# A change to a kernel

A Trainium2 kernel in raw Bass for eight cores. Each change is traced through the code before it is run; then its result is given, and at the end why.

## The inputs

From the reference program:

~~~python
D_MODEL = 1024
BATCH = 1
SEQ = 512
DEPTH = 1
RMS_EPS = 1e-6
N_MOD = 6
POOL_WINDOWS = (2, 4, 8, 16)
POOL_WIDTH = D_MODEL // 2
POOL_GROUP = POOL_WIDTH // len(POOL_WINDOWS)
MLA_HEADS = 8
QK_NOPE = D_MODEL // 16
QK_ROPE = D_MODEL // 32
V_HEAD = D_MODEL // 16
Q_LORA = D_MODEL // 4
KV_LORA = D_MODEL // 8
ROPE_THETA = 10000.0
Q_BLOCK = 128
MLA_WIDTH = MLA_HEADS * V_HEAD
IN_WIDTH = POOL_WIDTH + Q_LORA + KV_LORA + QK_ROPE + 2 * D_MODEL
PEER_HEADS = 8
PEER_KEYS = 128
PEER_EXPERTS = PEER_KEYS * PEER_KEYS
PEER_QUERY = 256
PEER_TOPK = 16
PEER_CHUNK = 128
kernel_name = "hybrid_pool_mla_peer_block"
_drawn_inputs = setup_inputs
def setup_inputs(seed: int = 0) -> dict:
    key = jax.random.key(seed)
    ks = jax.random.split(key, 24)
    L, D = DEPTH, D_MODEL
    def nrm(k, shape, scale):
        return jax.random.normal(k, shape, jnp.float32) * scale
    def gain(k, shape):
        return 1.0 + nrm(k, shape, 0.01)
    return {
        "x": nrm(ks[0], (BATCH, SEQ, D), 1.0),
        "c": nrm(ks[1], (BATCH, D), 1.0),
        "w_ada": nrm(ks[2], (L, D, N_MOD * D), 0.5 * D ** -0.5),
        "b_ada": nrm(ks[3], (L, N_MOD * D), 0.01),
        "g_pre1": gain(ks[4], (L, D)),
        "g_post1": gain(ks[5], (L, D)),
        "w_in": nrm(ks[6], (L, D, IN_WIDTH), D ** -0.5),
        "w_pool_group": nrm(ks[7], (L, len(POOL_WINDOWS), POOL_GROUP, POOL_GROUP), POOL_GROUP ** -0.5),
        "pool_scale": 1.0 + nrm(ks[8], (L, POOL_WIDTH), 0.1),
        "w_pool_o": nrm(ks[9], (L, POOL_WIDTH, D), POOL_WIDTH ** -0.5),
        "g_q_lat": gain(ks[10], (L, Q_LORA)),
        "w_q_up": nrm(ks[11], (L, Q_LORA, MLA_HEADS * (QK_NOPE + QK_ROPE)), Q_LORA ** -0.5),
        "g_kv_lat": gain(ks[12], (L, KV_LORA)),
        "w_kv_up": nrm(ks[13], (L, KV_LORA, MLA_HEADS * (QK_NOPE + V_HEAD)), KV_LORA ** -0.5),
        "w_mla_o": nrm(ks[14], (L, MLA_WIDTH, D), MLA_WIDTH ** -0.5),
        "w_out": nrm(ks[15], (L, D, D), D ** -0.5),
        "g_pre2": gain(ks[16], (L, D)),
        "g_post2": gain(ks[17], (L, D)),
        "w_query": nrm(ks[18], (L, D, PEER_HEADS * PEER_QUERY), D ** -0.5),
        "sub_keys1": nrm(ks[19], (L, PEER_HEADS, PEER_KEYS, PEER_QUERY // 2), (PEER_QUERY // 2) ** -0.5),
        "sub_keys2": nrm(ks[20], (L, PEER_HEADS, PEER_KEYS, PEER_QUERY // 2), (PEER_QUERY // 2) ** -0.5),
        "expert_u": nrm(ks[21], (L, PEER_EXPERTS, D), D ** -0.5),
        "expert_v": nrm(ks[22], (L, PEER_EXPERTS, D), 0.1),
    }
def setup_inputs(seed=0):
    import zlib
    import numpy as np
    out = dict(_drawn_inputs(seed))
    spreads = {}
    factors = {'g_pre1': 3.284, 'g_post1': 3.279, 'g_q_lat': 8.0, 'g_kv_lat': 6.67, 'g_post2': 8.0}
    for name, (base, spread) in spreads.items():
        noise = np.random.default_rng([zlib.crc32(name.encode()), seed]).standard_normal(out[name].shape)
        drawn = base * np.exp(spread * noise) if base else spread * noise
        out[name] = __import__('jax').numpy.asarray(drawn.astype(out[name].dtype))
    for name, factor in factors.items():
        out[name] = (out[name] * factor).astype(out[name].dtype)
    return out
~~~

## The kernel

This version passes the check below. Parts that the changes do not touch are left out, as marked.

~~~python
from contextlib import ExitStack
import concourse.bass as bass
from concourse import mybir
F32 = mybir.dt.float32
U32 = mybir.dt.uint32
ALU = mybir.AluOpType
ACT = mybir.ActivationFunctionType
AX_X = mybir.AxisListType.X
CORES = 8
P = 128
SEQ, D = 512, 1024
TOK = SEQ // CORES
ND = D // P
HALF = 512
POOL_G = 4
PAST = 16
WIN = PAST + TOK
Q_LORA, KV_LORA, ROPE = 256, 128, 32
KVR = KV_LORA + ROPE
LATW = KVR + Q_LORA
HEADS, NOPE, VH = 8, 64, 64
QK = NOPE + ROPE
PAIRS = HEADS // 2
KCH = SEQ // P
SM_SCALE = float(QK) ** -0.5
EPS = 1e-6
RH, TOPK, KEYS = 8, 16, 128
RPAIRS = RH // 2
SLOTS = RPAIRS * TOPK
NEG = -3.0e38
KH = 2
W_POOL = 0
W_GATE = W_POOL + KH
W_PO = W_GATE + 2 * 2 * KH
W_MO = W_PO + 2
W_OUT = W_MO + 2
W_QUERY = W_OUT + 2 * KH
N_W = W_QUERY + RPAIRS * KH
RING = 8
BLOCK = 4 * HALF
GAP = 128
SHIFT1, SCALE1, GATE1, SHIFT2, SCALE2, GATE2 = range(6)
CHUNKS = [(SCALE1, 0), (SHIFT1, 0), (SCALE1, 1), (SHIFT1, 1)]
CHUNKS += [(vec, half) for vec in (GATE1, SHIFT2, SCALE2, GATE2) for half in range(2)]
N_A = KH * len(CHUNKS)
A_ROWS = KH * 4
A_LAST = N_A - 2 * KH
STREAM = [("A", i) for i in range(A_ROWS)] + [("W", 0), ("W", 1)]
X_AFTER = (("A", 0), ("A", 3))
LAT_AFTER = (("A", 3), ("A", 5))
TABLES_AFTER = ("A", A_ROWS - 1)
# ... lines 52 to 58 left out
PLACE = {block: j for j, block in enumerate(STREAM)}
assert len(PLACE) == N_W + N_A
GAINS = (GATE1, SCALE2, GATE2)
ROWS_BANK = (4, 5, 4, 6)
GAIN_BANK = (7, None, 5, 1)
Q_AT = 192
NB = 8
TAIL = 3
FULL = SLOTS - TAIL
TAIL_ORDER = ((0, 0), (1, 0), (0, 1), (2, 0), (1, 1), (2, 1))
BUSY = 6
TAB = {}
TABW = 0
# ... lines 72 to 75 left out
KEEPW = 2 * P + TOPK
ROWW = SEQ + 3 * D
LATE_ADA = (6, 9, 12, 15)
assert len(LATE_ADA) == N_A - A_LAST
NWD = 4
def build(nc, xa_in, cg_in, b_ada, wstream, lat_w, tab_in, k_upT, row_in, keys, expert_uv, out):
    base = (nc.sbuf_base + 31) // 32 * 32
    ctx = ExitStack()
    with ctx:
        def sem(name):
            return ctx.enter_context(nc.semaphore(name))
        def at(name, kb, shape, dt=F32):
            return nc.alloc_sbuf_tensor_at(name, shape, dt, offset=base + int(kb * 1024))
        bank = [ctx.enter_context(nc.psum_tensor(f"bank{i}", [P, HALF], F32)) for i in range(8)]
# ... lines 90 to 140 left out
        SSZ, SSH, SSY, SPARE = 0, 1, 2, 3
        ring = at("ring", 101, [P, RING, 4, HALF])
        mod = at("mod", 165, [P, 6, D])
        sg = at("sg", 165, [P, 2, HALF])
# ... lines 145 to 150 left out
        ident = keep[:, 0:P]
        fold = keep[:, P:2 * P]
        iota = keep[:, 2 * P:KEEPW]
# ... lines 154 to 161 left out
        top_if = at("top_if", 74, [P, 2, TOPK])
        best_v = at("best_v", 74.125, [P, TOPK])
        best_c = at("best_c", 74.1875, [P, TOPK], U32)
        best_ab = at("best_ab", 74.25, [P, 2, TOPK], U32)
        best_abf = at("best_abf", 74.375, [P, 2, TOPK])
        picks = at("picks", 74.5, [P, 2, TOPK])
# ... lines 168 to 170 left out
        eidx = at("eidx", 75, [P, RPAIRS, TOPK], U32)
# ... lines 172 to 180 left out
        cand = at("cand", 96.5, [P, 2, TOPK, TOPK])
        qrow = at("qrow", 98.5, [P, 2 * KEYS])
        cand2 = at("cand2", 99.5, [P, TOPK * TOPK])
# ... lines 184 to 193 left out
        s_wused = sem("weight_block_used")
# ... lines 195 to 278 left out
        s_sc = sem("scores_ready")
        s_eidx = sem("experts_picked")
        s_bv = sem("picks_shifted")
        s_ge = sem("picks_exp")
# ... lines 283 to 292 left out
        s_chain = sem("dve_chain")
        halves = [slice(c * HALF, (c + 1) * HALF) for c in range(2)]
        tiles = [slice(e * TOK, (e + 1) * TOK) for e in range(2)]
        block = ctx.enter_context(nc.Block())
        def ring_ready(kind, b):
            j = PLACE[kind, b]
            return s_ring[j % RING], 16 * (j // RING + 1)
        def ring_slot(kind, b):
            return PLACE[kind, b] % RING
        def multiplied(b):
            return s_wused, b + 1
        @block.sync
        def _(sp):
            for j, (kind, b) in enumerate(STREAM):
                if j >= RING:
                    k0, b0 = STREAM[j - RING]
                    sp.wait_ge(s_ada if k0 == "A" else s_wused, b0 + 1)
                sp.dma_start(ring[:, j % RING, :, :], wstream[j, :, 0:BLOCK].rearrange("p (k n) -> p k n", k=4)
                             ).then_inc(s_ring[j % RING], 16)
                if (kind, b) in X_AFTER:
                    i = X_AFTER.index((kind, b))
                    c = (slice(0, 1), slice(1, KCH))[i]
                    sp.dma_start(xa[:, c, :, :], xa_in[:, c, :, :]).then_inc(s_x[i], 16)
                if (kind, b) in LAT_AFTER:
                    i = LAT_AFTER.index((kind, b))
                    k = slice(4 * i, 4 * i + 4)
                    sp.dma_start(latw[:, k, :], lat_w[:, k, :]).then_inc(s_lat_w[i], 16)
                if (kind, b) == TABLES_AFTER:
# ... lines 321 to 324 left out
                    sp.wait_ge(s_ctxp, 1)
                    sp.dma_start(key_sb[:], keys).then_inc(s_keys, 16)
            sp.wait_ge(s_fin, 1)
            sp.dma_start(out[:, 0:HALF // 2], h[:, 0:HALF // 2]).then_inc(s_out[0], 16)
            sp.wait_ge(s_out[0], 16)
            sp.wait_ge(s_out[1], 16)
        @block.gpsimd
        def _(pool):
            nc.gpsimd.memset(ones[:], 1.0).then_inc(s_ones, 1)
            pool.wait_ge(s_ones, 1)
            nc.gpsimd.affine_select(out=ident, in_=ones[:], pattern=[[-1, P]], compare_op=ALU.is_equal, fill=0.0, base=0,
                                    channel_multiplier=1).then_inc(s_ident, 1)
            nc.gpsimd.memset(mod[:, 2:6, :], 0.0).then_inc(s_zero_r, 1)
            nc.gpsimd.memset(eps[:], EPS).then_inc(s_eps, 1)
            pool.wait_ge(s_ident, 1)
            for e in range(2):
                nc.gpsimd.tensor_tensor(fold[:, tiles[e]], ident[:, tiles[0]], ident[:, tiles[1]], ALU.add).then_inc(s_fold, 1)
            nc.gpsimd.iota(iota, pattern=[[1, TOPK]], base=0, channel_multiplier=0, allow_small_or_imprecise_dtypes=True
                           ).then_inc(s_fold, 1)
            for k in range(1, 4):
                pool.wait_ge(s_sqx, k + 1)
                if k >= 2:
                    pool.wait_ge(s_sqs, k - 1)
                nc.gpsimd.tensor_tensor(sqx[:, 0, :], sqx[:, 0, :], sqx[:, k, :], ALU.add).then_inc(s_sqs, 1)
            for half in range(2):
                pool.wait_ge(s_modc, 2 * half + 2)
                for k in range(4 * half, 4 * half + 4):
                    nc.gpsimd.tensor_copy(shift_bc[:, k, :], mcol[:, 1, k:k + 1].to_broadcast([P, P])).then_inc(s_sbc, 1)
                if half == 0:
                    pool.wait_ge(s_sqd, 1)
                    pool.wait_ge(s_sqs, 3)
                    nc.gpsimd.tensor_tensor(sqx[:, 0, :], sqx[:, 0, :], sqx[:, 4, :], ALU.add).then_inc(s_sqs, 1)
            pool.wait_ge(s_tab, 16)
            pool.wait_ge(s_kvp, KCH)
            for i in range(2):
                nc.gpsimd.tensor_copy(wr[:, :, :, i * ROPE:(i + 1) * ROPE], wq[:, :, :, NOPE:QK]).then_inc(s_wr, 1)
            for n in range(FULL):
                p, k = divmod(n, TOPK)
                if k == 0:
                    pool.wait_ge(s_eidx, p + 1)
                if n >= NB:
                    pool.wait_ge(s_y, n - NB + 1)
                index = bass.IndirectOffsetOnAxis(ap=eidx[:, p, k:k + 1], axis=0)
                nc.gpsimd.indirect_dma_start(raw[:, n % NB].rearrange("p a d -> p (a d)"), None, expert_uv, index
                                             ).then_inc(s_got[n % NB], 16)
            pool.wait_ge(s_eidx, RPAIRS + 1)
            half_rows = expert_uv.rearrange("e (i d) -> (e i) d", i=2)
            for t, i in TAIL_ORDER:
                n = FULL + t
                if i == 0:
                    pool.wait_ge(s_y, n - NB + 1)
                index = bass.IndirectOffsetOnAxis(ap=last_idx[:, i, t:t + 1], axis=0)
                nc.gpsimd.indirect_dma_start(raw[:, n % NB, i, :], None, half_rows, index).then_inc(s_last[t][i], 16)
        @block.scalar
        def _(act):
            a = nc.scalar
            a.dma_start(cg_rows[:], cg_in).then_inc(s_c, 16)
            act.wait_ge(s_zero_c, 1)
            a.dma_start(mod[0:1, 0:2, :], b_ada[0:2, :].unsqueeze(0)).then_inc(s_bias, 16)
            act.wait_ge(s_csm, 1)
            a.activation(csm[:, 2, :], csm[:, 0, :], ACT.Sigmoid).then_inc(s_sig_c, 1)
            act.wait_ge(s_zero_r, 1)
            a.dma_start(mod[0:1, 2:6, :], b_ada[2:6, :].unsqueeze(0)).then_inc(s_bias_rows, 16)
            act.wait_ge(s_x[0], 16)
            a.activation(sqw[:], xa[:, 0, :, 0:WIN], ACT.Square).then_inc(s_sqw, 1)
            act.wait_ge(s_hT, 1)
            for e in range(2):
                a.activation(h[tiles[e], :], bank[5 + e][0:TOK, :], ACT.Copy).then_inc(s_h0, 1)
            act.wait_ge(s_var, 1)
            a.activation(rxw[:], rxw[:], ACT.Sqrt).then_inc(s_std, 1)
            act.wait_ge(s_x[1], 16)
            for k in range(ND):
                a.activation(sqx[:, k, :].rearrange("p (c n) -> p c n", c=KCH), xa[:, :, k, :], ACT.Square
                             ).then_inc(s_sqx, 1)
            for kh in range(KH):
                act.wait_ge(s_modc, 2 * kh + 1)
                if kh == 0:
                    act.wait_ge(s_xwn, 1)
                for k in range(4 * kh, 4 * kh + 4):
                    act.wait_ge(s_sqx, k + 1)
                    a.activation(xa[:, :, k, :], xa[:, :, k, :], ACT.Copy, scale=mcol[:, 0, k:k + 1]).then_inc(s_xs, 1)
            act.wait_ge(s_var, 2)
            a.activation(rrow[:], rrow[:], ACT.Sqrt).then_inc(s_std, 1)
            act.wait_ge(s_kvb, 1)
            a.activation(kvbias[:], bank[1][:, 0:KVR], ACT.Copy).then_inc(s_kvbias, 1)
# ... lines 410 to 444 left out
            for g in range(2):
                act.wait_ge(*multiplied(W_GATE + 4 * g + 3))
                a.activation(sg[:, g, :], bank[g][:], ACT.Sigmoid).then_inc(s_sg, 1)
            act.wait_ge(s_mtr, 1)
            a.activation(mT[:], bank[1][:].rearrange("p (k e t) -> p k e t", k=4, e=2), ACT.Copy).then_inc(s_mT, 1)
            def squares(rows, col):
                a.activation(junk[:], rows, ACT.Square, accum_out=stat[:, col:col + 1]).then_inc(s_sq, 1)
            def sqrt_table():
                a.activation(stat[:, SPARE:SPARE + 1], eps[:], ACT.Sqrt)
            def root(col, n):
                act.wait_ge(s_ss, n)
                a.activation(stat[:, col:col + 1], bank[7][:, 0:1], ACT.Sqrt, bias=eps[:], scale=1.0 / D
                             ).then_inc(s_std, 1)
            act.wait_ge(s_eps, 1)
            sqrt_table()
            act.wait_ge(*multiplied(W_OUT + 3))
            squares(bank[2][:], SSZ)
            root(SSZ, 1)
# ... lines 463 to 468 left out
            def query(p):
                act.wait_ge(*multiplied(W_QUERY + KH * p + 1))
                if p:
                    act.wait_ge(s_qtr, p)
                a.activation(qrow[:], bank[2 + p % 2][:, 0:2 * KEYS], ACT.Copy).then_inc(s_qrow, 1)
                act.wait_ge(s_qtr, p + 1)
                if p:
# ... lines 476 to 478 left out
                act.wait_ge(s_scr, p + 1)
                a.activation(sc[:, p, :, :], bank[5][:, 0:2 * KEYS].rearrange("p (s k) -> p s k", s=2), ACT.Copy
                             ).then_inc(s_sc, 1)
            def picks_exp(p):
                act.wait_ge(s_bv, p + 1)
                a.activation(gexp[:, 1, :], gexp[:, 0, :], ACT.Exp).then_inc(s_ge, 1)
            query(0)
            for e in range(2):
                act.wait_ge(s_dupp, e + 1)
                a.activation(xn2d[:, e, :], bank[6 if e == 0 else 1][:], ACT.Copy).then_inc(s_dup, 1)
            query(1)
            picks_exp(0)
            query(2)
            query(3)
            for n in range(SLOTS):
                p, k = divmod(n, TOPK)
                col = slice(n, n + 1)
                act.wait_ge(s_dot, n + 1)
                a.activation(gel[:, col], actv[:, col], ACT.Gelu_apprx_tanh).then_inc(s_gelu, 1)
# ... lines 498 to 515 left out
        def _(dve):
            v = nc.vector
            count = [0]
            def link(ins):
                count[0] += 1
                ins.then_inc(s_chain, 1)
                dve.wait_ge(s_chain, count[0])
            def scaled(o, rows, r, g):
                return v.scalar_tensor_tensor(o, rows, r, g, ALU.mult, ALU.mult)
            def mean(o, sums, n):
                v.tensor_scalar(o, sums, 1.0 / n, EPS, ALU.mult, ALU.add).then_inc(s_var, 1)
            def ada_block(i):
                q, kh = divmod(i, KH)
                vec, half = CHUNKS[q]
                m = mod[:, vec, halves[half]]
                dve.wait_ge(*ring_ready("A", i))
                for k in range(4):
                    last = v.scalar_tensor_tensor(m, ring[:, ring_slot("A", i), k, :],
                                                  csm[:, 2, 4 * kh + k:4 * kh + k + 1], m, ALU.mult, ALU.add)
                    if k < 3:
                        link(last)
                last.then_inc(s_ada, 1)
                dve.wait_ge(s_ada, i + 1)
            def ada_columns(q):
                dve.wait_ge(s_adc, q + 1)
                vec, half = CHUNKS[q]
                cols = slice(4 * half, 4 * half + 4)
                if vec == SCALE1:
                    v.scalar_tensor_tensor(mcol[:, 0, cols], bank[7][:, 0:4], 1.0, csm[:, 1, cols], ALU.add, ALU.mult
                                           ).then_inc(s_modc, 1)
                else:
                    v.tensor_copy(mcol[:, 1, cols], bank[7][:, 0:4]).then_inc(s_modc, 1)
            def ada_rows(vec):
                n = (GATE1, SHIFT2, SCALE2, GATE2).index(vec)
                dve.wait_ge(s_adp, n + 1)
                m, s = mod[:, vec, 0:HALF], bank[ROWS_BANK[n]][:]
                if vec == SHIFT2:
                    last = v.tensor_copy(m, s)
                else:
                    link(v.tensor_copy(m, bank[GAIN_BANK[n]][:]))
                    last = v.scalar_tensor_tensor(m, s, 1.0 if vec == SCALE2 else 0.0, m, ALU.add, ALU.mult)
                last.then_inc(s_mod, 1)
# ... lines 558 to 560 left out
            dve.wait_ge(s_sig_c, 1)
            link(v.tensor_tensor(csm[:, 2, :], csm[:, 0, :], csm[:, 2, :], ALU.mult))
            dve.wait_ge(s_bias, 16)
            ada_block(0)
# ... lines 565 to 568 left out
            dve.wait_ge(s_std, 1)
            link(v.reciprocal(rxw[:], rxw[:]))
            v.tensor_tensor(xw[:], xa[:, 0, :, 0:WIN], rxw[:].unsqueeze(1).to_broadcast([P, ND, WIN]), ALU.mult
                            ).then_inc(s_xwn, 1)
            dve.wait_ge(s_xwn, 1)
            ada_columns(0)
            ada_block(3)
            def normed(k):
                v.tensor_scalar(xw[:, k, :], xw[:, k, :], mcol[:, 0, k:k + 1], mcol[:, 1, k:k + 1],
                                ALU.mult, ALU.add).then_inc(s_xn, 1)
            for half in range(2):
                if half:
                    dve.wait_ge(s_sqx, ND)
                    for k in range(5, ND):
                        last = v.tensor_tensor(sqx[:, 4, :], sqx[:, 4, :], sqx[:, k, :], ALU.add)
                        if k < ND - 1:
                            link(last)
                    last.then_inc(s_sqd, 1)
                    ada_block(4)
# ... lines 588 to 597 left out
            dve.wait_ge(s_std, 2)
            link(v.reciprocal(rrow[:], rrow[:]))
            dve.wait_ge(s_qp, 1)
            for i in range(2):
# ... lines 602 to 604 left out
            for i in range(KCH):
                dve.wait_ge(s_kvp, i + 1)
                v.scalar_tensor_tensor(lat[:, i, :], bank[2 + i][:, 0:KVR], rrow[:, i:i + 1], kvbias[:],
                                       ALU.mult, ALU.add).then_inc(s_lat, 1)
            dve.wait_ge(s_tab, 16)
            dve.wait_ge(s_qsum, 1)
# ... lines 611 to 613 left out
            HR = ROPE // 2
            kr = [lat[:, :, KV_LORA + i * HR:KV_LORA + (i + 1) * HR] for i in range(2)]
            dve.wait_ge(s_lat, KCH)
            for i in range(2):
                v.tensor_tensor(rtmp[:, 0, :, i, :], kr[i], rope_k_sb[:, 0], ALU.mult)
                last = v.tensor_tensor(rtmp[:, 1, :, i, :], kr[1 - i], rope_k_sb[:, 1], ALU.mult)
            link(last)
            dve.wait_ge(s_std, 4)
            v.reciprocal(kss[:], kss[:])
            link(v.reciprocal(rq[:], rq[:]))
            for i in range(2):
                last = scaled(qlT[:, i, :], qlT[:, i, :], gq[:, i:i + 1], rq[:])
# ... lines 626 to 628 left out
            last.then_inc(s_kvr, 1)
            for i, (places, op) in enumerate(((slice(4, 8, 3), ALU.subtract), (slice(5, 7), ALU.add))):
                two = [rtmp[:, t, :, i, :].unsqueeze(2).to_broadcast([P, KCH, 2, HR]) for t in range(2)]
                last = v.tensor_tensor(kr4[:, :, places, :], two[0], two[1], op)
            last.then_inc(s_kr4, 1)
# ... lines 634 to 637 left out
            v.scalar_tensor_tensor(qh[rot[0]:rot[1]], bank[4][rot[0]:rot[1], :].rearrange("p (h t) -> p h t", h=HEADS),
                                   SM_SCALE, rope_q_sb[rot[0]:rot[1], :].unsqueeze(1).to_broadcast([P - NOPE, HEADS, TOK]),
                                   ALU.mult, ALU.mult).then_inc(s_qrot, 1)
            dve.wait_ge(s_krtr, 1)
            v.tensor_copy(krT[NOPE:P, :], bank[3][NOPE:P, :]).then_inc(s_krT, 1)
            ada_block(9)
            ada_block(10)
            dve.wait_ge(s_keypos, 1)
            link(v.tensor_scalar(mask[:], bank[7][:], place, -1e30, ALU.is_gt, ALU.mult))
            ada_block(11)
            for p in range(PAIRS):
                dve.wait_ge(s_att, p + 1)
                link(v.tensor_tensor(bank[2 + p][:], bank[2 + p][:], mask[:], ALU.add))
                v.tensor_reduce(nmax[:, p:p + 1], bank[2 + p][:], AX_X, ALU.max, negate=True).then_inc(s_max, 1)
            for p in range(PAIRS):
                dve.wait_ge(s_exp, p + 1)
                link(v.reciprocal(rinv[:, p:p + 1], rsum[:, p:p + 1]))
                v.tensor_scalar(pr[:, p, :], pr[:, p, :], rinv[:, p:p + 1], None, ALU.mult).then_inc(s_pn, 1)
            for p in (1, 3):
                dve.wait_ge(s_ptr, p + 1)
                v.tensor_copy(prT[:, :, p, :], bank[2 + p][:].rearrange("p (c t) -> p c t", c=KCH)).then_inc(s_ptd, 1)
            dve.wait_ge(s_band, 1)
            v.tensor_copy(mx[:], bank[6][:, 0:POOL_G * TOK].rearrange("p (g t) -> p g t", g=POOL_G)).then_inc(s_mx, 1)
            ada_block(12)
            dve.wait_ge(s_op, 1)
            v.tensor_copy(oT[:], bank[6][:, 0:PAIRS * TOK].rearrange("p (k t) -> p k t", k=PAIRS)).then_inc(s_oT, 1)
            ada_block(13)
            ada_block(14)
            ada_rows(GATE1)
            ada_block(15)
            ada_block(16)
            ada_rows(SHIFT2)
            for i in range(17, A_LAST):
                ada_block(i)
            dve.wait_ge(*multiplied(W_PO + 1))
            dve.wait_ge(s_sg, 2)
            v.tensor_tensor(sg[:, 0, :], bank[2][:], sg[:, 0, :], ALU.mult).then_inc(s_ma, 1)
            ada_rows(SCALE2)
            dve.wait_ge(*multiplied(W_MO + 1))
            link(v.tensor_tensor(sg[:, 1, :], bank[3][:], sg[:, 1, :], ALU.mult))
            dve.wait_ge(s_ma, 1)
            v.tensor_tensor(sg[:, 0, :], sg[:, 0, :], sg[:, 1, :], ALU.add).then_inc(s_mg, 1)
            dve.wait_ge(s_mod, 2)
            def rstd_rows(col, n):
                r = stat[:, col:col + 1]
                dve.wait_ge(s_std, n)
                link(v.reciprocal(r, r))
                return r
            link(scaled(xn2[:], bank[2][:], rstd_rows(SSZ, 5), mod[:, GATE1, 0:HALF]))
            dve.wait_ge(s_h0, 2)
            v.tensor_tensor(h[:], h[:], xn2[:], ALU.add).then_inc(s_h1, 1)
            dve.wait_ge(s_h1, 1)
            dve.wait_ge(s_mod, 3)
            link(scaled(xn2[:], h[:], rstd_rows(SSH, 6), mod[:, SCALE2, 0:HALF]))
            v.tensor_tensor(xn2[:], xn2[:], mod[:, SHIFT2, 0:HALF], ALU.add).then_inc(s_xn2, 1)
            def top16(pieces):
                for vals, idx, src, rest in pieces:
                    last = v.max(vals[:, 0:8], src)
                link(last)
                for vals, idx, src, rest in pieces:
                    v.max_index(idx[:, 0:8], vals[:, 0:8], src)
                    last = v.match_replace(rest, vals[:, 0:8], src, NEG)
                link(last)
                for vals, idx, src, rest in pieces:
                    last = v.max(vals[:, 8:16], rest)
                link(last)
                for vals, idx, src, rest in pieces:
                    last = v.max_index(idx[:, 8:16], vals[:, 8:16], rest)
                link(last)
            def spread(t, dim):
                return t.unsqueeze(dim).to_broadcast([P, TOPK, TOPK])
            def spread2(t, dim):
                return t.unsqueeze(dim).to_broadcast([P, 2, TOPK, TOPK])
            def route(p):
                dve.wait_ge(s_sc, p + 1)
                top16([(top_v[:, s, :], top_i[:, s, :], sc[:, p, s, :], sc2[:, s, :]) for s in range(2)])
                v.tensor_copy(top_if[:], top_i[:])
                sums = cand[:, 0, :, :]
                link(v.tensor_tensor(sums, spread(top_v[:, 0, :], 2), spread(top_v[:, 1, :], 1), ALU.add))
                top16([(best_v, best_c, sums.rearrange("p a b -> p (a b)"), cand2[:])])
                if p:
                    dve.wait_ge(s_ge, p)
                v.tensor_tensor(gexp[:, 0, :], best_v[:], best_v[:, 0:1].to_broadcast([P, TOPK]), ALU.subtract
                                ).then_inc(s_bv, 1)
                v.tensor_scalar(best_ab[:, 0, :], best_c[:], 4, None, ALU.logical_shift_right)
                link(v.tensor_scalar(best_ab[:, 1, :], best_c[:], TOPK - 1, None, ALU.bitwise_and))
                link(v.tensor_copy(best_abf[:], best_ab[:]))
                for s in range(2):
                    last = v.tensor_tensor(cand[:, s], spread(best_abf[:, s, :], 2), spread(iota, 1), ALU.is_equal)
                link(last)
                for s in range(2):
                    last = v.tensor_tensor(cand[:, s], cand[:, s], spread(top_if[:, s, :], 1), ALU.mult)
                link(last)
                link(v.tensor_reduce(picks[:].rearrange("p s k -> p (s k)"), cand[:].rearrange("p s k a -> p (s k) a"),
                                     AX_X, ALU.add))
                v.scalar_tensor_tensor(eidx[:, p, :], picks[:, 0, :], float(KEYS), picks[:, 1, :], ALU.mult, ALU.add
                                       ).then_inc(s_eidx, 1)
                if p == RPAIRS - 1:
                    dve.wait_ge(s_eidx, RPAIRS)
                    last_picks = eidx[:, p, TOPK - TAIL:TOPK]
                    v.tensor_scalar(last_idx[:, 0, :], last_picks, 2.0, None, ALU.mult)
                    v.tensor_scalar(last_idx[:, 1, :], last_picks, 2.0, 1.0, ALU.mult, ALU.add).then_inc(s_eidx, 1)
            def gates(p):
                dve.wait_ge(s_ge, p + 1)
                link(v.tensor_reduce(gsum[:, 0:1], gexp[:, 1, :], AX_X, ALU.add))
                link(v.reciprocal(gsum[:, 1:2], gsum[:, 0:1]))
                if p >= 2:
                    dve.wait_ge(s_wg, TOPK * (p - 1))
                v.tensor_scalar(gate[:, p % 2, :], gexp[:, 1, :], gsum[:, 1:2], None, ALU.mult).then_inc(s_gate, 1)
            route(0)
            gates(0)
            dve.wait_ge(s_dup, 2)
            for n in range(SLOTS):
                p, k = divmod(n, TOPK)
                dve.wait_ge(*((s_got[n % NB], 16 * (n // NB + 1)) if n < FULL else (s_last[n - FULL][0], 16)))
                v.scalar_tensor_tensor(raw[:, n % NB, 0, :], raw[:, n % NB, 0, :], 1.0,
                                       xn2d[:].rearrange("p e n -> p (e n)"), ALU.mult, ALU.mult,
                                       accum_out=actv[:, n:n + 1]).then_inc(s_dot, 1)
                if n in LATE_ADA:
                    ada_block(A_LAST + LATE_ADA.index(n))
                if n == LATE_ADA[-1] + 4:
                    ada_rows(GATE2)
                if k == 2 and p + 1 < RPAIRS:
                    route(p + 1)
                if k == 5 and p + 1 < RPAIRS:
                    gates(p + 1)
            dve.wait_ge(s_mod, 4)
            dve.wait_ge(s_sq, 3)
            v.tensor_tensor(xn2[:], bank[0][:], mod[:, GATE2, 0:HALF], ALU.mult)
            r = rstd_rows(SSY, 7)
            for i in range(2):
                cols = slice(i * HALF // 2, (i + 1) * HALF // 2)
                v.scalar_tensor_tensor(h[:, cols], xn2[:, cols], r, h[:, cols], ALU.mult, ALU.add).then_inc(s_fin, 1)
        @block.tensor
        def _(pe):
            def matmul(o, l, r, first, last):
                return nc.tensor.matmul(o, l, r, start=bool(first), stop=bool(last))
            def weights(b):
                pe.wait_ge(*ring_ready("W", b))
                return ring[:, ring_slot("W", b), :, :]
            pe.wait_ge(s_ident, 1)
            pe.wait_ge(s_c, 16)
            nc.tensor.transpose(bank[7][:, 0:2 * ND], cg_rows[:], keep[0:2 * ND, 0:2 * ND]).then_inc(s_ctr, 1)
            pe.wait_ge(s_x[0], 16)
            for k in range(ND):
                e, j = divmod(k, 4)
                last = nc.tensor.transpose(bank[5 + e][0:TOK, j * P:(j + 1) * P], xa[:, 0, k, PAST:WIN], ident)
            last.then_inc(s_hT, 1)
            pe.wait_ge(s_sqw, 1)
# ... lines 787 to 789 left out
            def ada_sum_columns(q):
                pe.wait_ge(s_ada, KH * (q + 1))
                if q:
                    pe.wait_ge(s_modc, q)
                else:
                    pe.wait_ge(s_csm, 1)
                vec, half = CHUNKS[q]
                for k in range(4):
                    col = half * HALF + k * P
                    last = matmul(bank[7][:, k:k + 1], mod[:, vec, col:col + P], ones[:, 0:1], True, True)
                last.then_inc(s_adc, 1)
            def ada_sum_rows(n):
                vec = (GATE1, SHIFT2, SCALE2, GATE2)[n]
                pe.wait_ge(s_ada, A_ROWS + 4 * (n + 1))
                if GAIN_BANK[n]:
                    pe.wait_ge(s_rows, 16)
                    for e in range(2):
                        matmul(bank[GAIN_BANK[n]][tiles[e], :], ones[0:1, 0:TOK], gains[:, GAINS.index(vec), halves[e]],
                               True, True)
                for e in range(2):
                    last = matmul(bank[ROWS_BANK[n]][tiles[e], :], ones[:, 0:TOK], mod[:, vec, halves[e]], True, True)
                last.then_inc(s_adp, 1)
            def beside(o, l, r, clears, last):
                return nc.tensor.matmul(o, l, r, start=bool(clears), stop=bool(last), skip_group_check=True)
            def latents(k):
                pe.wait_ge(s_xs, k + 1)
                for i in range(KCH):
                    last = beside(bank[2 + i][:, 0:KVR], xa[:, i, k, :], latw[:, k, 0:KVR], k == 0, k == ND - 1)
                    if k == ND - 1:
                        last.then_inc(s_kvp, 1)
            def q_latents(k):
                pe.wait_ge(s_xn, k + 1)
                for i in range(2):
                    last = beside(bank[2 + i][:, Q_AT:Q_AT + TOK], latw[:, k, KVR + i * P:KVR + (i + 1) * P],
                                  xw[:, k, PAST:WIN], False, k == ND - 1)
                if k == ND - 1:
                    last.then_inc(s_qp, 1)
            def kv_bias(k):
                pe.wait_ge(s_sbc, k + 1)
                last = matmul(bank[1][:, 0:KVR], shift_bc[:, k, :], latw[:, k, 0:KVR], k == 0, k == ND - 1)
                if k == ND - 1:
                    last.then_inc(s_kvb, 1)
# ... lines 832 to 843 left out
            for i in range(KCH):
                last = matmul(bank[0][:, i:i + 1], sqx[:, 0, i * P:(i + 1) * P], ones[:, 0:1], True, True)
            last.then_inc(s_rss, 1)
            ada_sum_columns(3)
            for k in range(4, 8):
                q_latents(k)
                kv_bias(k)
            def packed(lhsT, b, o, k0, first, final):
                w = [weights(b), weights(b + 1)]
                for j in range(4):
                    for e in range(2):
                        last = matmul(o[tiles[e], :], lhsT(k0 + j), w[e][:, j, :], first and j == 0, final and j == 3)
                        if j == 3:
                            last.then_inc(s_wused, 1)
            def gate_half(g, kh):
                if kh == 0:
                    pe.wait_ge(*((s_var, 2) if g == 0 else (s_kvbias, 1)))
                packed(lambda k: xw[:, k, PAST:WIN], W_GATE + 4 * g + 2 * kh, bank[g], 4 * kh, kh == 0, kh == 1)
            pe.wait_ge(s_modc, 4)
            pe.wait_ge(s_qsq, 1)
# ... lines 864 to 866 left out
            def pool_half(kh):
                w = weights(W_POOL + kh)
                for j in range(4):
                    last = matmul(bank[6][0:WIN, :], xw[:, 4 * kh + j, :], w[:, j, :], kh + j == 0, kh and j == 3)
                last.then_inc(s_wused, 1)
# ... lines 872 to 876 left out
            for hd in range(HEADS):
                cols = slice(hd * TOK, (hd + 1) * TOK)
                for k in range(2):
                    matmul(bank[4][0:NOPE, cols], wq[:, k, hd, 0:NOPE], qlT[:, k, :], k == 0, k == 1)
# ... lines 881 to 884 left out
            for i in range(KCH):
                last = nc.tensor.transpose(bank[2][:, i * P:(i + 1) * P], kvr[:, i, :], ident)
            last.then_inc(s_kvtr, 1)
            pe.wait_ge(s_kr4, 1)
            for i in range(KCH):
                last = nc.tensor.transpose(bank[3][:, i * P:(i + 1) * P], kr4[:, i].rearrange("p a b -> p (a b)"), ident)
            last.then_inc(s_krtr, 1)
            pool_half(1)
            pe.wait_ge(s_wk, 16)
            pe.wait_ge(s_QT, 1)
            for hd in range(HEADS):
                last = matmul(bank[5][:, hd * TOK:(hd + 1) * TOK], wkT[:, hd, :], qh[0:NOPE, hd, :], True, True)
            last.then_inc(s_qap, 1)
            pe.wait_ge(s_rows, 16)
            pe.wait_ge(s_var, 4)
            matmul(bank[7][:], ones[0:1, :], token, True, True).then_inc(s_keypos, 1)
            def score_rope(p, first, final):
                return matmul(bank[2 + p][:], qh[NOPE:P, 2 * p:2 * p + 2, :], krT[NOPE:P, :], first, final)
            def score_latent(p, first, final):
                return matmul(bank[2 + p][:], qa[:, 2 * p:2 * p + 2, :], kvT[:], first, final)
            pe.wait_ge(s_qrot, 1)
            pe.wait_ge(s_kvT, 1)
            pe.wait_ge(s_krT, 1)
            for p in range(3):
                score_rope(p, True, False)
            gate_half(0, 0)
            pe.wait_ge(s_qa, 1)
            for p in range(3):
                score_latent(p, False, True).then_inc(s_att, 1)
            score_rope(3, True, False)
            score_latent(3, False, True).then_inc(s_att, 1)
            gate_half(0, 1)
            for p in range(PAIRS):
                pe.wait_ge(s_pn, p + 1)
                for c in range(KCH):
                    last = nc.tensor.transpose(bank[2 + p][:, c * P:(c + 1) * P], pr[:, p, c * P:(c + 1) * P], ident)
                last.then_inc(s_ptr, 1)
            pe.wait_ge(s_xps, 1)
            for g in range(POOL_G):
                last = matmul(bank[6][:, g * TOK:(g + 1) * TOK], xpool[:, g * P:(g + 1) * P], band[0:WIN, g, :], True, True)
            last.then_inc(s_band, 1)
            pe.wait_ge(s_pta, 2)
            pe.wait_ge(s_ptd, 2)
            for c in range(KCH):
                last = matmul(bank[7][:], kvr[:, c, :], prT[:, c, :, :], c == 0, c == KCH - 1)
            last.then_inc(s_ctxp, 1)
            pe.wait_ge(s_mx, 1)
            for g in range(POOL_G):
                last = matmul(bank[6][:, (POOL_G + g) * TOK:(POOL_G + g + 1) * TOK], wgr[:, g, :], mx[:, g, :], True, True)
            last.then_inc(s_yp, 1)
            pe.wait_ge(s_ctx, 1)
            pe.wait_ge(s_ypT, 1)
            for hd in range(HEADS):
                last = matmul(bank[6][hd % 2 * VH:(hd % 2 + 1) * VH, (hd // 2) * TOK:(hd // 2 + 1) * TOK], wv[:, hd, :],
                              ctxT[:, hd, :], True, True)
            last.then_inc(s_op, 1)
            gate_half(1, 0)
            ada_sum_rows(0)
            gate_half(1, 1)
            ada_sum_rows(1)
            packed(lambda k: ypT[:, k, :], W_PO, bank[2], 0, True, True)
            pe.wait_ge(s_mod, 2)
            ada_sum_rows(2)
            pe.wait_ge(s_oT, 1)
            packed(lambda k: oT[:, k, :], W_MO, bank[3], 0, True, True)
            def turn(rows, o, n, signal):
                for k in range(n):
                    last = nc.tensor.transpose(o[:, k * P:(k + 1) * P], rows[:, k * P:(k + 1) * P], ident)
                last.then_inc(signal, 1)
            pe.wait_ge(s_mg, 1)
            turn(sg[:, 0, :], bank[1], 4, s_mtr)
            pe.wait_ge(s_mT, 1)
            for kh in range(KH):
                packed(lambda k: mT[:, k % 4, k // 4, :], W_OUT + 2 * kh, bank[2], 4 * kh, kh == 0, kh == 1)
            def fold_squares(col, n):
                pe.wait_ge(s_sq, n)
                matmul(bank[7][:, 0:1], fold, stat[:, col:col + 1], True, True).then_inc(s_ss, 1)
            fold_squares(SSZ, 1)
            fold_squares(SSH, 2)
            pe.wait_ge(s_xn2, 1)
            turn(xn2[:], bank[3], 4, s_xtr)
            pe.wait_ge(s_xT, 1)
            for p in range(RPAIRS):
                if p >= 2:
                    pe.wait_ge(s_qrow, p - 1)
                for kh in range(KH):
                    w = weights(W_QUERY + KH * p + kh)
                    for j in range(4):
                        for e in range(2):
                            last = matmul(bank[2 + p % 2][tiles[e], 0:2 * KEYS], xn2T[:, j, kh, :],
                                          w[:, j, e * 2 * KEYS:(e + 1) * 2 * KEYS], kh + j == 0, kh and j == 3)
                    last.then_inc(s_wused, 1)
                pe.wait_ge(s_qrow, p + 1)
                if p:
                    pe.wait_ge(s_qT, p)
                else:
                    pe.wait_ge(s_mod, 3)
                turn(qrow, bank[4], 2, s_qtr)
                pe.wait_ge(s_qT, p + 1)
                if p:
                    pe.wait_ge(s_sc, p)
                else:
                    pe.wait_ge(s_keys, 16)
                for s in range(2):
                    for e in range(2):
                        last = matmul(bank[5][tiles[e], s * KEYS:(s + 1) * KEYS], qT[:, s, e, :],
                                      key_sb[:, s * RH + 2 * p + e, :], True, True)
                last.then_inc(s_scr, 1)
                if p == 0:
                    for e in range(2):
                        matmul(bank[6 if e == 0 else 1][:], fold[tiles[e], :], xn2[tiles[e], :], True, True
                               ).then_inc(s_dupp, 1)
            def expert(n):
                pe.wait_ge(s_wd, n + 1)
                pe.wait_ge(*((s_got[n % NB], 16 * (n // NB + 1)) if n < FULL else (s_last[n - FULL][1], 16)))
                for e in range(2):
                    last = matmul(bank[0][tiles[e], :], wd[:, n % NWD, :], raw[:, n % NB, 1, halves[e]],
                                  n == 0, n == SLOTS - 1)
                last.then_inc(s_y, 1)
            for n in range(SLOTS):
                expert(n)
                if FULL - BUSY <= n < FULL:
                    matmul(bank[2][:], ones[:], xn2d[:, 0, :], True, True)
                if n == LATE_ADA[-1] + 2:
                    ada_sum_rows(3)
            fold_squares(SSY, 3)
def kernel(**inputs):
# ... lines 1012 to 1016 left out
    def blocks(w):
        rows, cols = w.shape
        b = w.reshape(rows // HALF, 4, P, cols // HALF, HALF).transpose(3, 0, 2, 1, 4)
        return b.reshape(cols // HALF, rows // HALF, P, 4 * HALF)
    w_in = a["w_in"][0]
    KV0 = HALF + Q_LORA
    KR0 = KV0 + KV_LORA
    G0 = KR0 + ROPE
    def stream():
# ... lines 1026 to 1035 left out
        for j, (kind, i) in enumerate(STREAM):
            placed[j, :, 0:BLOCK] = (modulation if kind == "A" else weights)[i]
        return placed
    def chunks(w):
        return w.reshape(-1, P, w.shape[-1]).transpose(1, 0, 2)
    lat_w = chunks(np.concatenate([w_in[:, KV0:G0], w_in[:, HALF:KV0]], -1))
    qu = a["w_q_up"][0].reshape(Q_LORA, HEADS, QK)
    q_up = qu.reshape(2, P, HEADS, QK).transpose(1, 0, 2, 3)
    kvu = a["w_kv_up"][0].reshape(KV_LORA, HEADS, NOPE + VH)
    inv = f(1) / (f(10000.0) ** (np.arange(0, ROPE, 2, dtype=f) / f(ROPE)))
    ang = np.arange(SEQ, dtype=f)[:, None] * inv[None, :].astype(f)
    cos, sin = np.cos(ang).astype(f), np.sin(ang).astype(f)
    rope_q = np.concatenate([cos, cos, sin, -sin], 1)
    def band(first):
        b = np.zeros((WIN, POOL_G, TOK), f)
        for g, w in enumerate((2, 4, 8, 16)):
            for t in range(TOK):
                n = min(first + t + 1, w)
                b[PAST + t - n + 1:PAST + t + 1, g, t] = f(1) / f(n)
                b[PAST + t, g, t] -= f(1)
        return b
    x = a["x"][0]
    k12 = np.concatenate([a["sub_keys1"][0], a["sub_keys2"][0]], axis=0)
# ... lines 1059 to 1072 left out
    def own(core):
        first = core * TOK
        mine = slice(first, first + TOK)
        window = np.arange(first - PAST, first + TOK) if first else np.concatenate([TOK + np.arange(PAST), np.arange(TOK)])
        order = np.concatenate([window, np.setdiff1d(np.arange(SEQ), window)])
        pos = first + np.arange(P) % TOK
        mixed = {
            **tables, "rope_k": np.stack([t[order].reshape(KCH, P, ROPE // 2).transpose(1, 0, 2) for t in (cos, sin)], 1),
            "band": np.pad(band(first), ((0, P - WIN), (0, 0), (0, 0))),
            "rope_q": np.pad(rope_q[mine].T, ((NOPE, 0), (0, 0))),
            "place": pos[:, None].astype(f),
        }
        return {
            "xa": x[order].reshape(KCH, P, ND, P).transpose(3, 0, 2, 1),
            "row": np.concatenate([order.astype(f)[None, :], a["g_post1"], a["g_pre2"], a["g_post2"]], 1),
            "tab": np.concatenate([mixed[name].reshape(P, -1) for name in TAB], 1),
        }
    shared = {k: np.ascontiguousarray(v) for k, v in shared.items()}
    in_maps = []
    for core in range(CORES):
# ... lines 1093 to 1097 left out
    for name in names:
        v = in_maps[0][f"in_{name}"]
        args.append(nc.dram_tensor(f"in_{name}", v.shape, mybir.dt.from_np(v.dtype), kind="ExternalInput").ap())
    args.append(nc.dram_tensor("out_0", (P, HALF), F32, kind="ExternalOutput").ap())
# ... lines 1102 to 1106 left out
~~~

## The check

Each version is built for the chip and then run in the instruction-level simulator with its race detector on. The run must end, and the outputs must be finite and agree with the reference within bounds. A version can fail by a data race, a semaphore race, a deadlock, NaN or inf, wrong values, a read of memory that it has not written, or a refusal by the build. The simulator fills memory that was never written with NaN and refuses most reads of bytes that still belong to an earlier tile. The race detector takes semaphore waits and drains, with what follows from them, as order. Queue order serves between TensorE's matmuls and transposes, except in the row-tile case below; on another engine it does not order a compute instruction's write after an earlier compute instruction's read, whatever the distance. It also counts as data races, when nothing orders them, two engines on one PSUM bank and 32-partition quadrant, reads included; two matmuls from different row tiles of one tiling mode into one bank and quadrant; and two Pool instructions in which different Q7 cores both read or both write the same 16 partitions, the cores being counted from each operand's start partition. A wait on an engine's compute instruction covers its earlier compute instructions. Most reads of SBUF or PSUM bytes last written under another tensor's name are refused, padding included.

## Change 1, to the kernel above

~~~diff
--- before.py
+++ after.py
@@ -361,13 +361,15 @@
             for n in range(FULL):
                 p, k = divmod(n, TOPK)
                 if k == 0:
-                    pool.wait_ge(s_eidx, p + 1)
+                    pool.wait_ge(s_eidx, p + 2 if p else 1)
+                elif n == TOPK // 2:
+                    pool.wait_ge(s_eidx, 2)
                 if n >= NB:
                     pool.wait_ge(s_y, n - NB + 1)
                 index = bass.IndirectOffsetOnAxis(ap=eidx[:, p, k:k + 1], axis=0)
                 nc.gpsimd.indirect_dma_start(raw[:, n % NB].rearrange("p a d -> p (a d)"), None, expert_uv, index
                                              ).then_inc(s_got[n % NB], 16)
-            pool.wait_ge(s_eidx, RPAIRS + 1)
+            pool.wait_ge(s_eidx, RPAIRS + 2)
             half_rows = expert_uv.rearrange("e (i d) -> (e i) d", i=2)
             for t, i in TAIL_ORDER:
                 n = FULL + t
@@ -690,7 +692,7 @@
             dve.wait_ge(s_mod, 3)
             link(scaled(xn2[:], h[:], rstd_rows(SSH, 6), mod[:, SCALE2, 0:HALF]))
             v.tensor_tensor(xn2[:], xn2[:], mod[:, SHIFT2, 0:HALF], ALU.add).then_inc(s_xn2, 1)
-            def top16(pieces):
+            def top16(pieces, between=None):
                 for vals, idx, src, rest in pieces:
                     last = v.max(vals[:, 0:8], src)
                 link(last)
@@ -698,6 +700,8 @@
                     v.max_index(idx[:, 0:8], vals[:, 0:8], src)
                     last = v.match_replace(rest, vals[:, 0:8], src, NEG)
                 link(last)
+                if between:
+                    between()
                 for vals, idx, src, rest in pieces:
                     last = v.max(vals[:, 8:16], rest)
                 link(last)
@@ -714,26 +718,34 @@
                 v.tensor_copy(top_if[:], top_i[:])
                 sums = cand[:, 0, :, :]
                 link(v.tensor_tensor(sums, spread(top_v[:, 0, :], 2), spread(top_v[:, 1, :], 1), ALU.add))
-                top16([(best_v, best_c, sums.rearrange("p a b -> p (a b)"), cand2[:])])
+                def decode(k0, k1):
+                    n = slice(k0, k1)
+                    w = k1 - k0
+                    def wide(t, dim):
+                        return t.unsqueeze(dim).to_broadcast([P, w, TOPK])
+                    v.tensor_scalar(best_ab[:, 0, n], best_c[:, n], 4, None, ALU.logical_shift_right)
+                    link(v.tensor_scalar(best_ab[:, 1, n], best_c[:, n], TOPK - 1, None, ALU.bitwise_and))
+                    link(v.tensor_copy(best_abf[:, :, n], best_ab[:, :, n]))
+                    for s in range(2):
+                        last = v.tensor_tensor(cand[:, s, n], wide(best_abf[:, s, n], 2), wide(iota, 1), ALU.is_equal)
+                    link(last)
+                    for s in range(2):
+                        last = v.tensor_tensor(cand[:, s, n], cand[:, s, n], wide(top_if[:, s, :], 1), ALU.mult)
+                    link(last)
+                    for s in range(2):
+                        last = v.tensor_reduce(picks[:, s, n], cand[:, s, n], AX_X, ALU.add)
+                    link(last)
+                    v.scalar_tensor_tensor(eidx[:, p, n], picks[:, 0, n], float(KEYS), picks[:, 1, n], ALU.mult, ALU.add
+                                           ).then_inc(s_eidx, 1)
+                top16([(best_v, best_c, sums.rearrange("p a b -> p (a b)"), cand2[:])],
+                      between=(lambda: decode(0, TOPK // 2)) if p == 0 else None)
                 if p:
                     dve.wait_ge(s_ge, p)
                 v.tensor_tensor(gexp[:, 0, :], best_v[:], best_v[:, 0:1].to_broadcast([P, TOPK]), ALU.subtract
                                 ).then_inc(s_bv, 1)
-                v.tensor_scalar(best_ab[:, 0, :], best_c[:], 4, None, ALU.logical_shift_right)
-                link(v.tensor_scalar(best_ab[:, 1, :], best_c[:], TOPK - 1, None, ALU.bitwise_and))
-                link(v.tensor_copy(best_abf[:], best_ab[:]))
-                for s in range(2):
-                    last = v.tensor_tensor(cand[:, s], spread(best_abf[:, s, :], 2), spread(iota, 1), ALU.is_equal)
-                link(last)
-                for s in range(2):
-                    last = v.tensor_tensor(cand[:, s], cand[:, s], spread(top_if[:, s, :], 1), ALU.mult)
-                link(last)
-                link(v.tensor_reduce(picks[:].rearrange("p s k -> p (s k)"), cand[:].rearrange("p s k a -> p (s k) a"),
-                                     AX_X, ALU.add))
-                v.scalar_tensor_tensor(eidx[:, p, :], picks[:, 0, :], float(KEYS), picks[:, 1, :], ALU.mult, ALU.add
-                                       ).then_inc(s_eidx, 1)
+                decode(TOPK // 2 if p == 0 else 0, TOPK)
                 if p == RPAIRS - 1:
-                    dve.wait_ge(s_eidx, RPAIRS)
+                    dve.wait_ge(s_eidx, RPAIRS + 1)
                     last_picks = eidx[:, p, TOPK - TAIL:TOPK]
                     v.tensor_scalar(last_idx[:, 0, :], last_picks, 2.0, None, ALU.mult)
                     v.tensor_scalar(last_idx[:, 1, :], last_picks, 2.0, 1.0, ALU.mult, ALU.add).then_inc(s_eidx, 1)
@@ -959,8 +971,13 @@
             def fold_squares(col, n):
                 pe.wait_ge(s_sq, n)
                 matmul(bank[7][:, 0:1], fold, stat[:, col:col + 1], True, True).then_inc(s_ss, 1)
+            def idle(n):
+                for _ in range(n):
+                    matmul(bank[6][:], ident, ring[:, ring_slot("W", W_OUT + 3), 0, :], True, True)
             fold_squares(SSZ, 1)
+            idle(4)
             fold_squares(SSH, 2)
+            idle(3)
             pe.wait_ge(s_xn2, 1)
             turn(xn2[:], bank[3], 4, s_xtr)
             pe.wait_ge(s_xT, 1)
~~~

### Trace

1. The hunks in order.
- Pool expert loop: the `s_eidx` thresholds become 1 at n=0, 2 at n=8, `p + 2` for later pairs, and `RPAIRS + 2` before the tail.
- `top16`: gains `between`, called after the link on `match_replace`.
- `route`: the index decode becomes `decode(k0, k1)` over columns of best_c, best_ab, best_abf, cand, picks and eidx. Pair 0 runs it in two halves, and the wait before last_idx becomes `RPAIRS + 1`.
- PE: `idle(n)` writes bank[6] from `ident` and from `ring[:, ring_slot("W", W_OUT + 3), 0, :]`. Four run after `fold_squares(SSZ, 1)` and three after `fold_squares(SSH, 2)`.

2. Semaphore count of `s_eidx`. Pair 0 raises it to 1 after columns 0..7 and to 2 after columns 8..15. Pair 1 gives 3, pair 2 gives 4, pair 3 gives 5, and last_idx gives 6. Pool waits: n=0 for 1, n=8 for 2 (`elif n == TOPK // 2`, reached since k=8), n=16 for 3, n=32 for 4, n=48 for 5, tail for 6. The DVE wait before reading last_picks is RPAIRS+1 = 5, which is the full pair 3. All increments come from DVE, in queue order, so the counts agree.

3. Does the early decode destroy `sums`, which is cand[:, 0]? `decode(0, 8)` writes cand[:, 0, 0:8]. Readers of `sums` are `v.max`, `max_index` and `match_replace`. The link after `match_replace` waits for them. After `between`, the second `max` and `max_index` search `rest`, i.e. cand2, and do not read `sums`. The overwrite is ordered and harmless.

4. Shapes and data order in decode. For k0=0, k1=8: `wide(best_abf[:, s, n], 2)` is [P,8,1] spread to [P,8,16], `wide(iota, 1)` is [P,1,16] spread to [P,8,16], and the reduce gives picks[:, s, 0:8]. best_c[:, 0:8] comes from `max_index` before the link. top_if is copied before the linked sum. Each stage is linked, the two `tensor_reduce` included, before eidx is formed. The last `scalar_tensor_tensor` has no link, but the next `v.max(best_v[:, 8:16], cand2)` touches neither eidx nor picks, and the second half writes columns 8..15 only. best_v 8..15 is complete (last link of top16) before gexp reads all of it. Pool reads eidx column k below 8 while DVE writes columns 8..15, so those bytes are disjoint.

5. Does the earlier first gather land on bytes still in use? The placement of `raw` is left out. Between the old signal and the new one, DVE at p=0 takes no wait on another engine, as `dve.wait_ge(s_ge, p)` is under `if p:`. So the gather inherits the same cross-engine order as before. DVE's own buffers touched in that span (best_v, best_c, cand, cand2, gexp and so on) are also used by route(1) while gathers fill `raw`, so they cannot lie inside it. This one closes.

6. bank[6] in `idle`. Its last earlier contents, the `s_op` matmuls, were read by DVE into oT, and PE passed `pe.wait_ge(s_oT, 1)` before W_MO. Later users are the `s_dupp` matmul and `ada_sum_rows(3)`, both PE with start set, in PE order. Neither ACT nor DVE reads bank[6] before `s_dupp` in the printed lines. Operands are legal: ident [128,128], moving [128,512], one bank.

7. The ring operand. Who may rewrite the slot of block W17 (W_OUT + 3 = 14 + 3)? `packed(... W_OUT + 2 * kh ...)` with kh=1 uses W16 and W17 and increments `s_wused` on the last matmuls, bringing it to 18. That is the release: SP runs `sp.wait_ge(s_ada if k0 == "A" else s_wused, b0 + 1)`, so block j+8 waits for `s_wused >= 18` and then starts a DMA into `ring[:, j % RING, :, :]`, the same slot. The idle matmuls are issued after that increment and carry no increment of their own. Nothing waits for them before the DMA.

8. Does block j+8 exist? N_W = 18 + 8 = 26, so eight query blocks W18..W25 remain. Lines that build STREAM are left out. With W blocks streamed in the order PE uses them, at least eight entries follow W17, so position j+8 is present.

9. Could SP be held at an earlier entry until the idles are over? Entries j+1..j+7 wait on the users of entries j-7..j-1. W blocks there are consumed before W17 is. A blocks up to A19 are done by DVE before its own `multiplied(W_PO + 1)` wait, also before the idles. Only A20..A23 are consumed late, at n = 6, 9, 12, 15. If A21 or a later one preceded W17, a query block behind it would need n=9. That needs gather 9, `s_y >= 2`, and therefore an expert matmul, which PE issues only after all four queries: a cycle that the passing kernel cannot have. A20 alone in front of W17 is not covered by this argument: the last query blocks would then wait for n=6. That is improbable, though the hidden lines do not exclude it.

10. Does any wait on PE's path order the DMA the other way? `fold_squares(SSZ, 1)` waits on `s_sq`, `fold_squares(SSH, 2)` on `s_sq`, and then `s_xn2`. None involves the `s_ring` completion of the new block. So the read is neither before the DMA by a semaphore nor after it. The wait at ACT and the DVE chain between the W17 matmul and the first idle give the DMA ample time to be in flight. The Trainium skill's DMA page says the ordering a kernel author has is the completion semaphore, and its architecture page says the engines synchronise only through semaphores. PE queue order does not reach a DMA issued by SP.

11. Weighing. The route and Pool changes hold up on counts and on data order. The `idle` operand reads a ring slot after handing it back through `s_wused`, while SP may refill it. The matmul result in bank[6] is discarded, so no value would go wrong, and the slot holds finite data, so no NaN is expected. The race detector should report PE's read against the refill DMA's write. The forecast is a data race, with the hidden stream order as the only doubt.

Verdict before the run: it fails with a data race (chance of passing: 8 in 100).

### Result

The version failed with a data race.

~~~text
RaceCondition: Single-core race (core 0)
READ(ring_90) without proper synchronization with prior op WRITE(ring_90) that updates block_loaded5 to 96, but this READ only waited on block_loaded5 >= 80. The prior op is SDMA packets on HWDGE queue of SP (qSPDynamicHW) engines 0,1,2,3,4,5,6,7,8,9,10,11,12,13,14,15 (#53 on engine 0).
Prior Instruction I-222 :  SP DMACopy wait:S[weight_block_used]>=18 out=[dt.float32@ring_90_set+10240:[[16384, 128], [1, 2048]]] in=[dt.float32@in_wstream_set+12533760:[[2176, 128], [1, 2048]]] queue=qSPDynamicHW mode=Copy oob_is_err=True cce_op=AluOpType.bypass single_packet=False ant_dge_precooked=True  update:S[block_loaded5]+=16
Current Instruction I-2254 :  PE Matmult out=[dt.float32@bank6_set:[[512, 128], [1, 512]]] in=[dt.float32@ring_90_set+10240:[[16384, 128], [1, 512]], dt.float32@keep_96_set:[[272, 128], [1, 128]]] start_tensor_calc=True stop_tensor_calc=True tile_size=(128, 128) tile_position=(0, 0) 
~~~

## Trying a fix

Step 7 found it, and its slot is 5: block 17 is position 37, fill five, the read's 80. The refill, `weight_block_used`>=18, is position 45, since 12533760 / (128 * 2176) = 45; its completion makes 96. The idle operand must come from memory never refilled, such as `keep`.

~~~diff
--- before.py
+++ after.py
@@ -974,9 +974,9 @@
             def idle(n):
                 for _ in range(n):
-                    matmul(bank[6][:], ident, ring[:, ring_slot("W", W_OUT + 3), 0, :], True, True)
+                    matmul(bank[6][:, 0:2 * P], ident, keep[:, 0:2 * P], True, True)
             fold_squares(SSZ, 1)
-            idle(4)
+            idle(8)
             fold_squares(SSH, 2)
-            idle(3)
+            idle(6)
             pe.wait_ge(s_xn2, 1)
             turn(xn2[:], bank[3], 4, s_xtr)
~~~

`keep[:, 0:2 * P]` holds only `ident` and `fold`, which PE already reads at these places and again later, so no refill can meet the idle reads. Doubling the counts to 8 and 6 keeps the streamed column total with half the width. The output stays in one bank, with start set, before `s_dupp`. The remaining risk is a fault that the race hid, in the split `decode` or in the earlier gathers; their counts and links hold up. Chance of passing: 90 in 100.

The patched version passed the check.

The run confirms that the race on `ring` is gone and that the split `decode` and earlier gathers pass with it; it was not run on a chip, and no hunk was tested alone. This is a cure: no wait is added and no part of the change is given up, though 14 matmuls of 256 columns replace 7 of 512. "must come from memory never refilled" is too strong: memory whose next write is ordered after the idle reads would also do.

## Why change 1 failed

The deciding rule is that only semaphore waits and drains, with what follows from them, order PE against a DMA that SP issues; the Trainium skill's DMA page names the completion semaphore for a read after a DMA. Before the change, PE's last read of W17 was the very matmul that released its slot.

On a chip the read could mix old and new weights, but nothing reads bank[6] before the `s_dupp` matmul overwrites it with start set, so by the code and the PSUM page outputs stay intact (not run).

The trace in hindsight. The forecast was right; step 7 decided it, and step 8 supplied the refill: 12 of 50 entries follow W17.

Step 10 is false in "The wait at ACT and the DVE chain between the W17 matmul and the first idle". The first idle follows `fold_squares(SSZ, 1)`, which waits only for `s_sq` >= 1, raised by ACT's `squares(bank[2][:], SSZ)`. The DVE chain precedes the three idles after `fold_squares(SSH, 2)`. The finding does not need it.

Steps 8 and 9 rested on the left-out STREAM lines. The result settles step 9's A20 doubt: 37 entries precede W17, which with both kinds in order are W0 to W16 and A0 to A19. Step 5 argued around the hidden placement of `raw`; the patched version keeps the early gather and passes.

To carry over. When a read is added, such as filler matmuls that keep TensorE busy, check that its operand has not already been handed back, unless another wait orders the read against the next write: a ring slot whose release semaphore an earlier matmul raised may be refilled by DMA, and PE's queue order does not hold that DMA off.
